# A change to a kernel

A Trainium2 kernel in raw Bass for eight cores. Each change is traced through the code before it is run; then its result is given, and at the end why.

## The inputs

From the reference program:

~~~python
D_MODEL = 1024
BATCH = 1
SEQ = 1024
DEPTH = 1
MEM_LEN = 256
MIX_WIDTH = D_MODEL
SGU_WIDTH = MIX_WIDTH // 2
SGU_GROUPS = 4
SGU_GROUP_DIM = SGU_WIDTH // SGU_GROUPS
CHUNK = 128
SB_WIDTH = MIX_WIDTH - SGU_WIDTH
SB_HEAD_DIM = 64
SB_HEADS = SB_WIDTH // SB_HEAD_DIM
Q_BLOCK = 128
XA_HEADS = 4
XA_HEAD_DIM = D_MODEL // XA_HEADS
D_FF = ((8 * D_MODEL // 3 + 127) // 128) * 128
IN_COLS = 2 * SGU_WIDTH + 3 * SB_WIDTH
EPS = 1e-6
kernel_name = "hybrid_sgu_stickbreaking_macaron_block"
_drawn_inputs = setup_inputs
def setup_inputs(seed: int = 0) -> dict:
    key = jax.random.key(seed)
    ks = iter(jax.random.split(key, 40))
    L, D, F = DEPTH, D_MODEL, D_FF
    def nrm(shape, scale):
        return jax.random.normal(next(ks), shape, jnp.float32) * scale
    def gain(shape):
        return 1.0 + nrm(shape, 0.02)
    return {
        "x": nrm((BATCH, SEQ, D), 1.0),
        "mem": nrm((BATCH, MEM_LEN, D), 1.0),
        "ffn1_pre_g": gain((L, D)),
        "ffn1_post_g": gain((L, D)),
        "ffn1_w_gate": nrm((L, D, F), D ** -0.5),
        "ffn1_w_up": nrm((L, D, F), D ** -0.5),
        "ffn1_w_down": nrm((L, F, D), F ** -0.5),
        "mix_pre_g": gain((L, D)),
        "mix_post_g": gain((L, D)),
        "w_in": nrm((L, D, IN_COLS), D ** -0.5),
        "sgu_norm_g": gain((L, SGU_GROUPS, SGU_GROUP_DIM)),
        "sgu_norm_b": nrm((L, SGU_GROUPS, SGU_GROUP_DIM), 0.02),
        "sgu_w_s": nrm((L, SGU_GROUPS, CHUNK, CHUNK), CHUNK ** -0.5),
        "sgu_b_s": 1.0 + nrm((L, SGU_GROUPS, CHUNK), 0.02),
        "sgu_out_g": gain((L, SGU_WIDTH)),
        "sb_out_g": gain((L, SB_WIDTH)),
        "w_out": nrm((L, MIX_WIDTH, D), MIX_WIDTH ** -0.5),
        "xa_pre_g": gain((L, D)),
        "xa_post_g": gain((L, D)),
        "mem_norm_g": gain((L, D)),
        "xa_w_q": nrm((L, D, XA_HEADS * XA_HEAD_DIM), D ** -0.5),
        "xa_w_kv": nrm((L, D, 2 * XA_HEADS * XA_HEAD_DIM), D ** -0.5),
        "xa_w_o": nrm((L, XA_HEADS * XA_HEAD_DIM, D), (XA_HEADS * XA_HEAD_DIM) ** -0.5),
        "ffn2_pre_g": gain((L, D)),
        "ffn2_post_g": gain((L, D)),
        "ffn2_w_gate": nrm((L, D, F), D ** -0.5),
        "ffn2_w_up": nrm((L, D, F), D ** -0.5),
        "ffn2_w_down": nrm((L, F, D), F ** -0.5),
        "final_norm_g": gain((L, D)),
    }
def setup_inputs(seed=0):
    import zlib
    import numpy as np
    out = dict(_drawn_inputs(seed))
    spreads = {}
    factors = {'ffn1_pre_g': 3.788,
     'ffn1_post_g': 5.889,
     'mix_pre_g': 3.41,
     'mix_post_g': 4.324,
     'sgu_norm_g': 8.0,
     'sgu_norm_b': 22.224,
     'sgu_b_s': 7.769,
     'sgu_out_g': 6.225,
     'sb_out_g': 5.747,
     'xa_pre_g': 5.025,
     'xa_post_g': 19.06,
     'mem_norm_g': 3.277,
     'ffn2_pre_g': 86.186,
     'ffn2_post_g': 176.425,
     'final_norm_g': 20.539}
    for name, (base, spread) in spreads.items():
        noise = np.random.default_rng([zlib.crc32(name.encode()), seed]).standard_normal(out[name].shape)
        drawn = base * np.exp(spread * noise) if base else spread * noise
        out[name] = __import__('jax').numpy.asarray(drawn.astype(out[name].dtype))
    for name, factor in factors.items():
        out[name] = (out[name] * factor).astype(out[name].dtype)
    return out
~~~

## The kernel

This version passes the check below. Parts that the changes do not touch are left out, as marked.

~~~python
from contextlib import ExitStack
import concourse.bass as bass
from concourse import mybir
ACT = mybir.ActivationFunctionType
ALU = mybir.AluOpType
AX = mybir.AxisListType
F32 = mybir.dt.float32
F32R = mybir.dt.float32r
BF16 = mybir.dt.bfloat16
CORES = 8
P = 128
BANK = 512
EPS = 1e-6
MASKED = -1e30
def build(nc, a, out):
    S, D = a["x"].shape
    M = a["mem"].shape[1]
    FF = a["ffn1_w_gate"].shape[2]
    G, CH = a["sgu_w_s"].shape[1:3]
    SW = a["sgu_out_g"].shape[1]
    GD = SW // G
    SBW = a["sb_out_g"].shape[1]
    HD = 64
    SBH = SBW // HD
    XHEADS = 4
    XHD = D // XHEADS
    NT = S // P
    OWN = NT - 1
    NK = D // P
    NM = M // P
    NF = FF // P
    CHUNKS = NF // 2
    UNITS = 2 * CHUNKS
    PAIRS = NT // 2
    SLOT = 2 * D
    HALF = S // 2
    COLS = 256
    K_GROUPS = 2 * SBW // P
    XK_BLOCKS = D // COLS
    U_COLS, VG_COLS, Q_COLS = 0, SW, 2 * SW
    K_COLS, V_COLS = 2 * SW + SBW, 2 * SW + 2 * SBW
    assert S == D == 1024 and NF % 2 == 0 and CH == P and GD == P and HALF == BANK == SW == SBW and NM == 2
# ... lines 43 to 48 stand in the diff
            return ctx.enter_context(nc.semaphore(name))
        def sems(stage, *names):
            return {n: sem(f"{stage}_{n}") for n in names}
        def sb(name, shape, dt=F32):
            return ctx.enter_context(nc.sbuf_tensor(name, shape, dt))
# ... lines 54 to 72 stand in the diff
        ws_t, = overlay(("ws_t", [P, G, P], F32))
        square_out = sb("square_out", [P, D], BF16)
        probs_t, = overlay(("probs_t", [P, D], F32))
# ... lines 76 to 83 stand in the diff
            ("m_hi", [P, NK, M], F32R), ("m_lo", [P, NK, M], F32R))
        ring_gh, _, ring_i = overlay(("ring_gh", [P, 2, 2, SLOT], F32), ("past_gh", [P, 2 * SLOT], F32),
                                     ("ring_i", [P, 2, SLOT], F32))
        ring_gh_r, _, ring_i_r = overlay(("ring_gh_r", [P, 2, 2, SLOT], F32R), ("past_gh_r", [P, 2 * SLOT], F32R),
# ... lines 88 to 93 stand in the diff
        ring_j, xq_row, xq_t, probs = overlay(
            ("ring_j", [P, 2, SLOT], F32), ("xq_row", [P, D], F32), ("xq_t", [P, NK, P], F32),
            ("probs", [P, XHEADS, M], F32))
        ring_j_r, own_gate, own_hid, own_hid_hi, own_hid_lo = overlay(
            ("ring_j_r", [P, 2, SLOT], F32R), ("own_gate", [P, 2, COLS], F32), ("own_hid", [P, 2, COLS], F32),
            ("own_hid_hi", [P, 2, COLS], F32R), ("own_hid_lo", [P, 2, COLS], F32R))
        y = sb("y", [P, NT, D])
        h_own = y[:, OWN, :]
        v_sb, = overlay(("v_sb", [P, NT, SBW], F32))
        ring_k, = overlay(("ring_k", [P, 2, SLOT], F32))
        ring_k_r, = overlay(("ring_k_r", [P, 2, SLOT], F32R))
        hid_ring, = overlay(("hid_ring", [P, 2, 2, S], F32))
        hid_ring_r = sb("hid_ring_r", [P, 2, 2, S], F32R)
        product_1, sum_2, sum_3 = overlay(("product_1", [P, HALF], F32), ("sum_2", [P, HALF], F32),
                                          ("sum_3", [P, HALF], F32))
        normed = sb("normed", [P, 2, D])
        projected = normed[:, 1, :]
        b12_raw, = overlay(("b12_raw", [P, 2, BANK], F32))
        gain_post = sb("gain_post", [P, D])
        gain_pre = sb("gain_pre", [P, D])
        ps = ctx.enter_context(nc.psum_tensor("ps", [P, 8, BANK], F32))
        def bank(b, n=1):
            return ps[:, b:b + n, :].rearrange("p b c -> p (b c)")
        def turn_bank(t):
            return bank(4 + 2 * (t % 2), 2)
        x_in = a["x"]
        hid_dram = nc.dram_tensor("hid_scratch", [CHUNKS, P, 2, S], F32, kind="Internal").ap()
        RIGHTS = ("b11", "b22", "t1", "t2", "t3", "t4", "b21")
        RIGHT_OF = {1: "b11", 2: "b21", 3: "b22", 4: "t4", 5: "t1", 6: "t2", 7: "t3"}
        SUM_OF = {5: 0, 6: 1, 7: 2, 3: 3}
        BANK_OF = {1: 1, 6: 1, 7: 1, 4: 1, 5: 2, 3: 2, 2: 0}
        GATHER_START = (1, 2, 5)
        products = [(1, 1)]
        for u in range(1, UNITS):
            products += [(u, 2), (u, 6), (u, 5), (u, 7)] + [(u + 1, 1)] * (u + 1 < UNITS) + [(u, 4), (u, 3)]
# ... lines 129 to 138 stand in the diff
                return block_sums[:, SUM_OF[p], :].rearrange("p (k c) -> p k c", c=P)
            k, c = {1: (0, 0), 2: (1, 0), 4: (1, 1)}[p]
            return unit_block(u, c, k)
        def unit_block(u, c, k):
            whole = unit_raw[:, u % 2, :].rearrange("p (k c) -> p k c", c=2 * P)
            return whole[:, k * NK // 2:(k + 1) * NK // 2, c * P:(c + 1) * P]
        def by_tiles(x):
            return x.rearrange("p (k c) -> p k c", c=P)
# ... lines 147 to 153 stand in the diff
        def first_bank(g, t):
            return bank(((2, 6), (2, 3))[g][t])
# ... lines 156 to 162 stand in the diff
        def t_place(p):
            return t_raw[:, (p + 1) % 2]
        FIRST = NT % GROUP
        GROUPS = [list(range(FIRST))] + [list(range(t, t + GROUP)) for t in range(FIRST, NT, GROUP)]
        PLACE = {t: (g, j) for g, tiles in enumerate(GROUPS) for j, t in enumerate(tiles)}
        def down_bank(g, j):
            return 6 - 2 * j if g == 0 else 2 * j
        def value_bank(t):
            return t % 4
        def hid_part(n, part, r=True):
            g = n // CHUNKS
            width = 2 * len(GROUPS[g]) * P
            return (hid_ring_r if r else hid_ring)[:, n % 2, part, 0:width]
        ring_mem = {"A": (ring_a[:, 0, :], ring_a_r[:, 1, :], ring_a_r[:, 0, :]),
                    "I": (ring_i[:, 0, :], ring_i_r[:, 1, :], ring_i_r[:, 0, :]),
                    "J": (ring_j[:, 0, :], ring_j_r[:, 1, :], ring_j_r[:, 0, :]),
                    "K": (ring_k[:, 0, :], ring_k_r[:, 1, :], ring_k_r[:, 0, :])}
        for j, name in enumerate("DEF"):
            ring_mem[name] = (ring_def[:, j, 0, :], ring_def_r[:, j, 1, :], ring_def_r[:, j, 0, :])
        for j, name in enumerate("GH"):
            ring_mem[name] = (ring_gh[:, j, 0, :], ring_gh_r[:, j, 1, :], ring_gh_r[:, j, 0, :])
        def block_cols(name, c0):
            w = a[name][0].rearrange("(k p) c -> p k c", p=P)
            half = NK // 2
            return lambda dst: [(dst.rearrange("p (k c) -> p k c", c=COLS)[:, i * half:(i + 1) * half, :],
                                 w[:, i * half:(i + 1) * half, c0:c0 + COLS]) for i in range(2)]
        def block_rows(name, k0, c0):
            w = a[name][0].rearrange("(k p) c -> p k c", p=P)
            return lambda dst: [(dst.rearrange("p (k c) -> p k c", c=BANK)[:, 2 * i:2 * i + 2, :],
                                 w[:, k0 + 2 * i:k0 + 2 * i + 2, c0:c0 + BANK]) for i in range(2)]
        def block_gate_up(k0, j):
            def parts(dst):
                dst = dst.rearrange("p (k g c) -> p k g c", g=2, c=COLS)
                return [(dst[:, :, i, :], a[f"ffn2_w_{n}"][0].rearrange("(k p) c -> p k c", p=P)
                         [:, k0:k0 + 4, j * COLS:(j + 1) * COLS]) for i, n in enumerate(("gate", "up"))]
            return parts
        def block_down(j):
            w = a["ffn2_w_down"][0].rearrange("(f p) c -> p f c", p=P)
            return lambda dst: [(dst[:, f * D:(f + 1) * D], w[:, 2 * j + f, :]) for f in range(2)]
        def block_first_down(i):
            w = a["ffn1_w_down"][0].rearrange("(f p) c -> p f c", p=P)
            return lambda dst: [(dst[:, f * D:(f + 1) * D], w[:, 2 * i + f, :]) for f in range(2)]
        stream = []
        def put(*blocks):
            stream.extend(blocks)
            return len(stream) - len(blocks)
        def both_halves(name, c0):
            return [block_rows(name, 4 * s, c0) for s in range(2)]
        N_FIRST_DOWN = put(*[block_first_down(i) for _ in GROUPS for i in range(CHUNKS)])
        N_V = put(*both_halves("w_in", V_COLS))
        N_K = put(*[block_cols("w_in", K_COLS + b * COLS) for b in range(SBW // COLS)])
        N_Q = put(*both_halves("w_in", Q_COLS))
        N_VG = put(*both_halves("w_in", VG_COLS))
        N_U = put(*both_halves("w_in", U_COLS))
        N_MK = [put(block_cols("xa_w_kv", 0)), put(block_cols("xa_w_kv", COLS))]
        N_MV = [put(*both_halves("xa_w_kv", D))]
        N_WO = put(*both_halves("w_out", 0), *both_halves("w_out", BANK))
        N_MK += [put(block_cols("xa_w_kv", b * COLS)) for b in range(2, XK_BLOCKS)]
        N_XQ = put(*both_halves("xa_w_q", 0), *both_halves("xa_w_q", BANK))
        N_MV.append(put(*both_halves("xa_w_kv", D + BANK)))
        N_XO = put(*both_halves("xa_w_o", 0), *both_halves("xa_w_o", BANK))
        N_GU = [put(block_gate_up(0, 0), block_gate_up(4, 0))]
        N_DOWN = []
        for j in range(CHUNKS):
            if j + 1 < CHUNKS:
                N_GU.append(put(block_gate_up(0, j + 1), block_gate_up(4, j + 1)))
            N_DOWN.append(put(block_down(j)))
        POOL_EARLY = [N_MK[1], N_MV[0], N_MV[0] + 1]
        POOL_LATE = N_DOWN[1:-1]
        POOL_SPLITS = POOL_EARLY + POOL_LATE
        places = list(("DGFEH" + "DAFE" * N_V)[:N_V] + "DA" + "FEDA" * 3 + "FEGHJK" + "DAFEGHJKDA"
                      + "FEGHIJKDA" * len(stream))
        places = places[:len(stream)]
        PREVIOUS = [max((m for m in range(n) if places[m] == places[n]), default=None) for n in range(len(stream))]
        USE = [places[:n].count(places[n]) for n in range(len(stream))]
        def ring_raw(n):
            return ring_mem[places[n]][0]
        def ring_hi(n):
            return ring_mem[places[n]][1]
        def ring_lo(n):
# ... lines 243 to 255 left out
        norm0 = sems("norm0", *PRE, "turned", "b_hi", "b_lo", "b12", "t_raw", "t_hi", "t_lo", "t_last")
# ... lines 257 to 264 left out
        mem_full = sem("mem_full")
        ffn = sems("ffn", "first_hi", "first_lo", "first", "left_hi", "left_lo", "sums", "product", "p1", "u2", "u3", "c11",
                   "c22", "c12", "gate", "hid", "stored", "hid_hi", "hid_lo", "down")
        mix = sems("mix", "v", "v_done", "k", "k_done", "q_done", "vg", "u", "bn", "stats", "rstd", "centred", "gained",
                   "vn", "mixed", "out_a", "const", "ws_raw", "masked", "ws_turned", "ws", "padded", "q_turned", "q_full")
        sb_att = sems("sb", "z", "beta", "keep", "suffix", "attn", "turned", "attn_t", "av")
        xkv = sems("xkv", "k", "k_done", "v", "v_done")
        xatt = sems("xatt", "q_done", "q_turned", "q_full", "logits", "max", "neg", "probs", "recip", "scaled", "turned",
                    "probs_t", "o", "o_hi", "o_full")
        out_rows = [sem(f"out_rows{cb}") for cb in range(2)]
        ffn2 = sems("ffn2", "half", "gate", "hid", "turned", "hid_hi", "hid_full")
        stored_out = sem("stored_out")
        block = ctx.enter_context(nc.Block())
        def last_tile_done(t):
            g, _ = PLACE[t]
            if t == GROUPS[g][-1]:
                return ring_used, (g + 1) * CHUNKS
            return ffn["down"], t - g + 1
        def value_done(t):
            return (ring_used, N_V + 2) if t == OWN else (mix["v"], t + 1)
        EARLY_KEYS = 4
        def mem_key_bank(j):
            return 7 if j < EARLY_KEYS else 6 + j % 2
        def mem_value_bank(cb, t):
            return (7, 3)[t] if cb == 0 else t
        @block.sync
        def _(sp):
            def x_tile_load(n):
                if n >= 4:
                    sp.wait_ge(norm0["normed"], n - 3)
                t = X_ORDER[n]
                sp.dma_start(x_rows[:, n % 4, :], x_in[t * P:(t + 1) * P, :]).then_inc(x_tile[n % 4], 16)
            def unit_load(u):
                if u == 2:
                    sp.wait_ge(ffn["first"], len(FIRST_PARTS))
                elif u > 2:
                    sp.wait_ge(ffn["left_lo"], NUMBER[u - 2, 4] + 1)
                    sp.wait_ge(ffn["sums"], 4 * (u - 2))
                w = a[f"ffn1_w_{('gate', 'up')[u % 2]}"][0].rearrange("(k p) c -> p k c", p=P)
                dst = unit_raw[:, u % 2, :].rearrange("p (k c) -> p k c", c=2 * P)
                for i in range(2):
                    k = slice(i * NK // 2, (i + 1) * NK // 2)
                    sp.dma_start(dst[:, k, :], w[:, k, u // 2 * 2 * P:(u // 2 + 1) * 2 * P]).then_inc(unit_full[u % 2], 16)
            def hid_store(i):
                sp.wait_ge(ffn["hid"], 4 * (i + 1))
                sp.dma_start(hid_dram[i], hid_out[:, :, :]).then_inc(ffn["stored"], 16)
            x_tile_load(0)
            sp.dma_start(gain_pre[:, :], a["ffn1_pre_g"].broadcast_to((P, D))).then_inc(norm0["gains"], 16)
            for n in range(1, 4):
                x_tile_load(n)
            unit_load(0)
            for n in range(4, NT):
                x_tile_load(n)
            unit_load(1)
            sp.dma_start(sgu_bc[:, 0, :], a["sgu_norm_g"][0].rearrange("(o g) d -> o (g d)", o=1)
                         .broadcast_to((P, SW))).then_inc(mix["const"], 16)
            sp.dma_start(sgu_bc[:, 1, :], a["sgu_norm_b"][0].rearrange("(o g) d -> o (g d)", o=1)
                         .broadcast_to((P, SW))).then_inc(mix["const"], 16)
            sp.dma_start(small[:, 0:G], a["sgu_b_s"][0].rearrange("g t -> t g"),
                         allow_slow_non_contiguous=True).then_inc(mix["const"], 16)
            for u in range(2, UNITS):
                unit_load(u)
                if u % 2 == 1:
                    hid_store(u // 2 - 1)
            def ring_load(n):
                if PREVIOUS[n] is not None:
                    sp.wait_ge(ring_used, PREVIOUS[n] + 1)
                for dst, src in stream[n](ring_raw(n)):
                    sp.dma_start(dst, src).then_inc(ring_full[places[n]], 16)
            def hid_load(n):
                g, i = divmod(n, CHUNKS)
                tiles = GROUPS[g]
                if n >= 2:
                    sp.wait_ge(ring_used, n - 1)
                src = hid_dram[i][:, :, tiles[0] * P:(tiles[-1] + 1) * P]
                sp.dma_start(hid_part(n, 0, False).rearrange("p (f t) -> p f t", f=2), src).then_inc(hid_full[n % 2], 16)
            sp.wait_ge(ffn["left_lo"], NUMBER[UNITS - 1, 4] + 1)
            sp.wait_ge(ffn["sums"], 4 * (UNITS - 1))
            ring_load(0)
            sp.wait_ge(ffn["product"], NUMBER[UNITS - 1, 2] + 1)
            hid_load(0)
            hid_load(1)
            ring_load(1)
            sp.wait_ge(ffn["product"], len(products) - LEFTS // 2)
            ring_load(2)
            sp.wait_ge(ffn["product"], len(products))
            ring_load(3)
            ring_load(4)
            hid_load(2)
            ring_load(5)
            hid_load(3)
            hid_store(CHUNKS - 1)
            hid_load(4)
            sp.wait_ge(ffn["stored"], 16 * CHUNKS)
            ring_load(6)
            for n in range(5, N_V):
                hid_load(n)
                ring_load(n + 2)
            first_g = places.index("G", N_K)
            ring_load(N_K)
            sp.wait_ge(norm1["normed"], NT - 1)
            sp.dma_start(ws_raw[:, :, :], a["sgu_w_s"][0].rearrange("g t s -> t g s")).then_inc(mix["ws_raw"], 16)
            sp.wait_ge(norm1["h"], NT)
            sp.dma_start(resid_a[:, :, :], a["mem"][0].rearrange("(t p) d -> p t d", p=P)).then_inc(mem_full, 16)
            for n in range(N_K + 1, first_g):
                ring_load(n)
            sp.wait_ge(sb_att["av"], SBH)
            for n in range(first_g, len(stream)):
                if n == places.index("I"):
                    sp.wait_ge(ring_used, N_MV[1] + 2)
                ring_load(n)
            for cb in range(2):
                at = slice(cb * BANK, (cb + 1) * BANK)
                sp.wait_ge(out_rows[cb], 1)
                sp.dma_start(out[:, at], projected[:, at]).then_inc(stored_out, 16)
            sp.wait_ge(stored_out, 32)
        CONSTANT_STEPS = 7
        own_steps = [CONSTANT_STEPS]
        def after(pool, op):
            own_steps[0] += 1
            op.then_inc(own_result, 1)
            pool.wait_ge(own_result, own_steps[0])
        def rstd_y(pool, s, t, width=D, n=None):
            pool.wait_ge(s["sum_y"], (t if n is None else n) + 1)
            after(pool, pool.tensor_scalar(sums[:, t:t + 1], sums[:, t:t + 1], 1.0 / width, EPS, ALU.mult, ALU.add))
            pool.tensor_tensor(rstd[:, t:t + 1], sums[:, t:t + 1], half_pow[:, 0:1], ALU.pow).then_inc(s["rstd_y"], 1)
        def rstd_h(pool, s, t, width=D, n=None):
            col = slice(NT + t, NT + t + 1)
            pool.wait_ge(s["sum_h"], (t if n is None else n) + 1)
            after(pool, pool.tensor_scalar(sums[:, col], sums[:, col], 1.0 / width, EPS, ALU.mult, ALU.add))
            pool.tensor_tensor(rstd[:, col], sums[:, col], half_pow[:, 0:1], ALU.pow).then_inc(s["rstd_h"], 1)
        @block.gpsimd
        def _(pool):
            pool.memset(half_pow[:, :], -0.5).then_inc(own_result, 1)
            pool.memset(ident[:, :], 0.0).then_inc(own_result, 1)
            pool.memset(ident_bf[:, :], 0.0).then_inc(own_result, 1)
            pool.memset(causal_neg[:, :], 0.0).then_inc(own_result, 1)
            pool.wait_ge(own_result, 4)
            for m in (ident, ident_bf):
                pool.affine_select(out=m[:, :], in_=m[:, :], compare_op=ALU.not_equal, fill=1.0, base=0,
                                   pattern=[[-1, P]], channel_multiplier=1).then_inc(own_result, 1)
            pool.affine_select(out=causal_neg[:, :], in_=causal_neg[:, :], compare_op=ALU.is_gt, fill=MASKED,
                               base=0, pattern=[[-1, P]], channel_multiplier=1).then_inc(own_result, 1)
            def block_sum(u, m):
                a11, a12, a21, a22 = (unit_block(u, c, k) for c in range(2) for k in range(2))
                s1, s2, s3, s4 = (by_tiles(block_sums[:, n, :]) for n in range(4))
                dst, x, z, op = ((s1, a21, a22, ALU.add), (s2, s1, a11, ALU.subtract),
                                 (s3, a11, a21, ALU.subtract), (s4, a12, s2, ALU.subtract))[m]
                if m == 0:
                    pool.wait_ge(unit_full[u % 2], 32 * (u // 2 + 1))
                if u > 1:
                    pool.wait_ge(ffn["left_lo"], NUMBER[u - 1, (5, 6, 7, 3)[m]] + 1)
                if m in (1, 3):
                    pool.wait_ge(ffn["sums"], 4 * (u - 1) + m)
                pool.tensor_tensor(dst, x, z, op).then_inc(ffn["sums"], 1)
            def x_sums(p):
                at = slice(p * P, (p + 1) * P)
                for m, name in enumerate(("t1", "t2", "t3", "t4")):
                    pool.wait_ge(norm0["t_hi"], 4 * p + m + 1)
                    pool.tensor_tensor(right(name, 1)[:, :, at], by_tiles(t_place(p)[:, m, :]),
                                       right(name, 0)[:, :, at].bitcast(F32), ALU.subtract).then_inc(norm0["t_lo"], 1)
            for n in range(4):
                rstd_h(pool, norm0, n)
            for b in range(2):
                pool.wait_ge(ffn["first_hi"], b + 1)
                pool.tensor_tensor(by_tiles(first_left(b, 1)), unit_block(0, b // 2, b % 2),
                                   by_tiles(first_left(b, 0).bitcast(F32)), ALU.subtract).then_inc(ffn["first_lo"], 1)
            for p in range(PAIRS - 1):
                for n in range(2 * p + 4, min(2 * p + 6, NT)):
# ... lines 434 to 458 left out
            pool.tensor_tensor(var, var, half_pow[:, 0:G], ALU.pow).then_inc(mix["rstd"], 1)
# ... lines 460 to 466 left out
            def own_rstd(k, col, summed, done):
# ... lines 468 to 472 left out
                pool.tensor_tensor(rstd[:, col:col + 1], both, half_pow[:, 0:1], ALU.pow).then_inc(own_norm[done], 1)
# ... lines 474 to 482 left out
        def _(act):
# ... lines 484 to 501 left out
            def x_square(n):
                act.wait_ge(x_tile[n % 4], 16 * (n // 4 + 1))
                square_sum(x_rows[:, n % 4, :], NT + n, norm0["sum_h"], n + 1)
            def x_blocks(p):
# ... lines 506 to 511 left out
                if p >= 2:
                    act.wait_ge(norm0["b_lo"], blocks_done(1))
                    act.wait_ge(norm0["t_raw"], 4 * (p - 1))
# ... lines 515 to 517 left out
                if p % 2:
# ... lines 519 to 523 left out
                    act.activation(b12_pairs(b12_split[:, 0]), b12_raw_pairs, ACT.Copy).then_inc(norm0["b_hi"], 1)
            def x_sums(p):
                at = slice(p * P, (p + 1) * P)
                for m, name in enumerate(("t1", "t2", "t3", "t4")):
                    act.wait_ge(norm0["t_raw"], 4 * p + m + 1)
                    act.activation(right(name, 0)[:, :, at], by_tiles(t_place(p)[:, m, :]), ACT.Copy)\
                       .then_inc(norm0["t_hi"], 1)
            def first_gate(part):
                g, t = FIRST_PARTS[part]
                act.wait_ge(ffn["first"], part + 1)
                act.activation(gate_act[:, :, g * 2 * P:(g + 1) * 2 * P].rearrange("p (c t) x -> p t c x", t=2)[:, t],
                               first_bank(g, t).rearrange("p (c x) -> p c x", c=2), ACT.Silu).then_inc(ffn["gate"], 1)
            def next_left_hi(q):
                u, p = products[q]
                if q >= LEFTS:
                    act.wait_ge(ffn["product"], q - LEFTS + 1)
                elif left_slot(q) == LEFTS // 2:
# ... lines 541 to 569 left out
            def gate_in_place(c, i, quarter):
                act.wait_ge(ffn[c], 2 * i)
                act.activation(gate_act[:, quarter, :], gate_act[:, quarter, :], ACT.Silu).then_inc(ffn["gate"], 1)
# ... lines 573 to 581 left out
            for q, (u, p) in enumerate(products):
                act.wait_ge(ffn["product"], q + 1)
# ... lines 584 to 595 left out
                if q + AHEAD < len(products):
                    next_left_hi(q + AHEAD)
                i = u // 2
                if u % 2 == 0:
                    if p == 6:
                        gate_in_place("c11", i, 0)
                    if p == 4:
                        gate_in_place("c22", i, 3)
                        act.wait_ge(ffn["hid"], 4 * i - 1)
                        act.activation(gate_act[:, 2, :], unit_bank(u, p), ACT.Silu).then_inc(ffn["gate"], 1)
                    if p == 3:
                        gate_in_place("c12", i, 1)
                if q == len(products) - 4:
                    next_hi(0)
                elif q == len(products) - 3:
# ... lines 611 to 613 left out
                elif q == len(products) - 2:
# ... lines 615 to 631 left out
            for n in range(N_V):
# ... lines 633 to 644 left out
                if n == 4:
                    act.wait_ge(ffn["left_lo"], len(products))
# ... lines 647 to 673 left out
            for idx in range(K_GROUPS):
# ... lines 675 to 677 left out
                act.activation(k_t[:, idx // 2, h * HALF:(h + 1) * HALF], bank(idx % 4), ACT.Copy).then_inc(mix["k_done"], 1)
# ... lines 679 to 733 left out
            def mem_values(cb, t):
                act.wait_ge(*((ring_used, N_MV[cb] + 2) if t else (xkv["v"], cb + 1)))
                act.activation(mem_v[:, t, cb * BANK:(cb + 1) * BANK], bank(mem_value_bank(cb, t)), ACT.Copy)\
                   .then_inc(xkv["v_done"], 1)
            def half_hi(s, n):
                cb = n % 2
                act.wait_ge(s["turned"], n + 1)
                act.activation(act_hi[:, cb * NK // 2:(cb + 1) * NK // 2, :],
                               bank(4 + cb).rearrange("p (k c) -> p k c", c=P), ACT.Copy).then_inc(s["x_hi"], 1)
            def own_square_y(k, cb, sem, done):
                act.wait_ge(sem, done)
                square_sum(bank(cb), Y_COL + 2 * k + cb, own_norm["sum_y"], 2 * k + cb + 1, BANK)
            def own_square_h(k, cb):
                act.wait_ge(own_norm["h"], 2 * k + cb + 1)
                square_sum(h_own[:, cb * BANK:(cb + 1) * BANK], H_COL + 2 * k + cb, own_norm["sum_h"], 2 * k + cb + 1, BANK)
# ... lines 749 to 774 left out
            for cb in range(2):
                act.wait_ge(ring_used, N_XQ + 2 * cb + 2)
                act.activation(xq_row[:, cb * BANK:(cb + 1) * BANK], bank(2 + cb), ACT.Copy, scale=rstd_n)\
# ... lines 778 to 788 left out
            for cb in range(2):
                act.wait_ge(xatt["o"], cb + 1)
                act.activation(act_hi[:, cb * NK // 2:(cb + 1) * NK // 2, :],
# ... lines 792 to 828 left out
            act.activation(projected[:, BANK:D], normed[:, 0, BANK:D], ACT.Copy,
                           scale=rstd[:, H_COL + 2 * NORM4:H_COL + 2 * NORM4 + 1]).then_inc(out_rows[1], 1)
        @block.vector
        def _(dve):
# ... lines 833 to 846 left out
            def x_normed(n):
# ... lines 848 to 850 left out
                dve.scalar_tensor_tensor(normed[:, n % 2, :], x_rows[:, n % 4, :], rstd[:, NT + n:NT + n + 1],
# ... lines 852 to 857 left out
            def x_sums(p):
# ... lines 859 to 864 left out
                dve.tensor_tensor(t1, b12_raw[:, p % 2, :], b11, ALU.subtract).then_inc(norm0["t_raw"], 1)
                dve.wait_ge(norm0["t_raw"], 4 * p + 1)
                dve.tensor_tensor(t2, b22, t1, ALU.subtract).then_inc(norm0["t_raw"], 1)
                dve.tensor_tensor(t3, b22, b12_raw[:, p % 2, :], ALU.subtract).then_inc(norm0["t_raw"], 1)
                dve.wait_ge(norm0["t_raw"], 4 * p + 2)
                dve.tensor_tensor(t4, b21, t2, ALU.subtract).then_inc(norm0["t_raw"], 1)
# ... lines 871 to 873 left out
            def x_lo_odd(p):
                x_lo_block(p, "b22", 2, X_BANKS[2 * p + 1][1])
                if p % 2:
                    dve.wait_ge(norm0["b_hi"], blocks_done(p))
                    dve.tensor_tensor(b12_pairs(b12_split[:, 1]), b12_raw_pairs, b12_pairs(b12_split[:, 0]).bitcast(F32),
# ... lines 879 to 920 left out
            QUARTER = {2: (0, "c11", product_1, "p1"), 7: (3, "c22", sum_3, "u3"), 3: (1, "c12", sum_2, "u2")}
            HID_ORDER = {2: 0, 7: 1, 4: 2, 3: 3}
            for q, (u, p) in enumerate(products):
                i, is_up = divmod(u, 2)
                if p in HID_ORDER:
                    quarter = QUARTER[p][0] if p in QUARTER else 2
                    c, t = divmod(quarter, 2)
                    hid = hid_out[:, c, t * HALF:(t + 1) * HALF]
                    gate = gate_act[:, quarter, :]
# ... lines 930 to 933 left out
                    dve.wait_ge(ffn["product"], q + 1)
                if p in QUARTER:
                    _, done, part, part_done = QUARTER[p]
                    dve.wait_ge(ffn[part_done], u)
                    total = unit_bank(u, 5 if p == 7 else p)
                    dve.tensor_tensor(hid if is_up else gate, part[:, :], total, ALU.add).then_inc(ffn[done], 1)
# ... lines 940 to 946 left out
                if q + AHEAD < len(products):
                    next_left_lo(q + AHEAD)
                if len(products) - 3 <= q < len(products) - 1:
                    next_lo(q - len(products) + 3)
                    hid_lo(q - len(products) + 3)
# ... lines 952 to 1058 left out
            def half_lo(s, n):
                cb = n % 2
                at = slice(cb * NK // 2, (cb + 1) * NK // 2)
# ... lines 1062 to 1064 left out
            def own_scaled(k, cb, weight):
                at = slice(cb * BANK, (cb + 1) * BANK)
# ... lines 1067 to 1071 left out
            def own_residual(k):
# ... lines 1073 to 1082 left out
                halves = [(cb, slice(cb * BANK, (cb + 1) * BANK)) for cb in range(2)]
# ... lines 1084 to 1105 left out
            half = NK // 2
# ... lines 1107 to 1127 left out
            for cb in range(2):
                at = slice(cb * BANK, (cb + 1) * BANK)
# ... lines 1130 to 1170 left out
            dve.tensor_scalar(projected[:, 0:BANK], normed[:, 0, 0:BANK],
# ... lines 1172 to 1176 left out
        def turn(pe, s, t):
            pe.wait_ge(s["normed"], t + 1)
            for k in range(NK):
                mm = pe.transpose(turn_bank(t)[:, k * P:(k + 1) * P], normed[:, t % 2, k * P:(k + 1) * P], ident[:, :])
            mm.then_inc(s["turned"], 1)
        def rows_part(pe, b, src_hi, src_lo, s, w_hi_, w_lo_, at):
            for k in range(4):
                kk = 4 * s + k
                mm = split3(pe, bank(b), src_hi[:, kk, at], src_lo[:, kk, at], w_hi_[:, k * BANK:(k + 1) * BANK],
                            w_lo_[:, k * BANK:(k + 1) * BANK], s == 0 and k == 0, s == 1 and k == 3)
            return mm
        def cols_group(pe, dst, n, c, src_hi, src_lo, at):
            for k in range(NK):
                w = slice(k * COLS + c * P, k * COLS + (c + 1) * P)
                mm = split3(pe, dst, ring_hi(n)[:, w], ring_lo(n)[:, w], src_hi[:, k, at], src_lo[:, k, at],
                            k == 0, k == NK - 1)
            return mm
        @block.tensor
        def _(pe):
            pe.wait_ge(own_result, CONSTANT_STEPS)
            def turn_x(n):
                pe.wait_ge(norm0["normed"], n + 1)
                if n in (4, 5, 6):
                    pe.wait_ge(norm0["t_raw"], (4, 8, 8)[n - 4])
# ... lines 1201 to 1204 left out
                for k in range(NK):
                    h, c = divmod(k, NK // 2)
# ... lines 1207 to 1209 left out
            def first_unit(part):
                g, t = FIRST_PARTS[part]
# ... lines 1212 to 1220 left out
                for c in range(2):
                    for kk in range(NK):
                        h, k = divmod(kk, NK // 2)
                        if (h, t) == (0, 1):
                            rh, rl = (b12_split[:, part, k, :] for part in range(2))
                        else:
                            rh, rl = (right(f"b{h + 1}{t + 1}", part)[:, k, at] for part in range(2))
                        lh, ll = (first_left(2 * c + h, part)[:, k * P:(k + 1) * P] for part in range(2))
                        mm = split3(pe, first_bank(g, t)[:, c * 2 * P:(c + 1) * 2 * P], lh, ll, rh, rl, kk == 0, kk == NK - 1)
# ... lines 1230 to 1240 left out
            pe.wait_ge(norm0["t_raw"], 4 * PAIRS)
            for q, (u, p) in enumerate(products):
# ... lines 1243 to 1263 left out
                for k in range(NK // 2):
                    at = slice(k * P, (k + 1) * P)
                    mm = split3(pe, unit_bank(u, p), left_hi(q)[:, at], left_lo(q)[:, at], right(RIGHT_OF[p], 0)[:, k, :],
                                right(RIGHT_OF[p], 1)[:, k, :], p in GATHER_START and k == 0,
                                k == NK // 2 - 1, p != 2)
                mm.then_inc(ffn["product"], 1)
            def split_ready(n):
                pe.wait_ge(*split_done(n))
            def turn_norm1(t):
# ... lines 1273 to 1275 left out
                for k in range(NK):
# ... lines 1277 to 1279 left out
            for n in range(N_V):
# ... lines 1281 to 1285 left out
                for j, t in enumerate(tiles):
# ... lines 1287 to 1291 left out
                    for h in range(2):
                        for f in range(2):
                            at = slice(f * D + h * BANK, f * D + (h + 1) * BANK)
# ... lines 1295 to 1319 left out
            for idx in range(K_GROUPS):
# ... lines 1321 to 1328 left out
                mm = cols_group(pe, bank(idx % 4), N_K + b, n // 2, x_hi, x_lo, slice(h * HALF, (h + 1) * HALF))
# ... lines 1330 to 1356 left out
            def scores(n):
# ... lines 1358 to 1367 left out
                for c in range(0, S, BANK):
                    pe.matmul(z[:, c:c + BANK], q[:, n // 2, :], k_t[:, n // 2, c:c + BANK], start=True, stop=c + BANK < S)
# ... lines 1370 to 1427 left out
            def turn_half(s, n):
                cb = n % 2
                pe.wait_ge(s["normed"], n + 1)
                for k in range(NK // 2):
                    at = slice(cb * BANK + k * P, cb * BANK + (k + 1) * P)
# ... lines 1433 to 1451 left out
            for cb in range(2):
                pe.wait_ge(xatt["q_done"], cb + 1)
                for k in range(BANK // P):
                    at = slice(cb * BANK + k * P, cb * BANK + (k + 1) * P)
                    mm = pe.transpose(bank(4 + cb)[:, k * P:(k + 1) * P], xq_row[:, at], ident[:, :])
                mm.then_inc(xatt["q_turned"], 1)
            pe.wait_ge(xkv["k_done"], NK)
            for cb in range(2):
                pe.wait_ge(xatt["q_full"], cb + 1)
                for h in (2 * cb, 2 * cb + 1):
                    for c in range(2):
                        mm = pe.matmul(bank(6, 2)[:, h * M:(h + 1) * M], xq_t[:, 2 * h + c, :], mem_k[:, 2 * h + c, :],
                                       start=c == 0, stop=c == 1)
                mm.then_inc(xatt["logits"], 1)
            pe.wait_ge(own_norm["scaled"], 2 * NORM2 + 2)
            mem_values(1, 0)
            for cb in range(2):
                for h in (2 * cb, 2 * cb + 1):
                    pe.wait_ge(xatt["scaled"], h + 1)
                    for m in range(NM):
                        at = slice((h % 2 * NM + m) * P, (h % 2 * NM + m + 1) * P)
                        mm = pe.transpose(bank(4 + cb)[:, at], probs[:, h, m * P:(m + 1) * P], ident[:, :])
                mm.then_inc(xatt["turned"], 1)
            mem_values(1, 1)
            for cb in range(2):
                pe.wait_ge(xatt["probs_t"], cb + 1)
                pe.wait_ge(xkv["v_done"], NM * (cb + 1))
                for k in range(cb * NK // 2, (cb + 1) * NK // 2):
                    h = k // (NK // XHEADS)
                    for m in range(NM):
                        mm = pe.matmul(bank(2, 2)[:, k * P:(k + 1) * P], mem_v[:, m, k * P:(k + 1) * P],
                                       probs_t[:, (h * NM + m) * P:(h * NM + m + 1) * P], start=m == 0, stop=m == NM - 1)
                mm.then_inc(xatt["o"], 1)
            for cb in range(2):
                own_rows(cb, N_XO + 2 * cb, act_hi, act_lo, whole, xatt["o_full"])
            turn_half(own_norm, 2 * NORM3)
            turn_half(own_norm, 2 * NORM3 + 1)
            def own_gate_up(j, s):
                n = N_GU[j] + s
                split_ready(n)
                if j == 0:
                    pe.wait_ge(own_norm["x_full"], 2 * NORM3 + s + 1)
                if s == 0 and j >= 2:
                    pe.wait_ge(ffn2["hid"], j - 1)
                rows_part(pe, 2 + j % 2, act_hi, act_lo, s, ring_hi(n), ring_lo(n), whole).then_inc(ring_used, 1)
            def own_down(j, halves=(0, 1)):
                n = N_DOWN[j]
                split_ready(n)
                pe.wait_ge(ffn2["hid_full"], j + 1)
                for cb in halves:
                    for f in range(2):
                        at = slice(f * D + cb * BANK, f * D + (cb + 1) * BANK)
                        tokens = slice(f * P, (f + 1) * P)
                        mm = split3(pe, bank(cb), own_hid_hi[:, j % 2, tokens], own_hid_lo[:, j % 2, tokens],
                                    ring_hi(n)[:, at], ring_lo(n)[:, at], j == 0 and f == 0, j == CHUNKS - 1 and f == 1)
                    if cb == 0 and j == CHUNKS - 1:
                        mm.then_inc(ffn2["half"], 1)
                if cb == 1:
                    mm.then_inc(ring_used, 1)
            def turn_hidden(j):
                pe.wait_ge(ffn2["hid"], j + 1)
                if j >= 2:
                    pe.wait_ge(ffn2["hid_full"], j - 1)
                for f in range(2):
                    at = slice(f * P, (f + 1) * P)
                    mm = pe.transpose(bank(4 + j % 2)[:, at], own_hid[:, j % 2, at], ident[:, :])
                mm.then_inc(ffn2["turned"], 1)
            for s in range(2):
                own_gate_up(0, s)
            for j in range(CHUNKS - 1):
                own_gate_up(j + 1, 0)
                turn_hidden(j)
                own_gate_up(j + 1, 1)
                if j + 2 < CHUNKS:
                    own_down(j)
            own_down(CHUNKS - 2, (0,))
            turn_hidden(CHUNKS - 1)
            own_down(CHUNKS - 2, (1,))
            own_down(CHUNKS - 1)
_INS = ["x", "mem", "ffn1_pre_g", "ffn1_post_g", "ffn1_w_gate", "ffn1_w_up", "ffn1_w_down", "mix_pre_g",
        "mix_post_g", "w_in", "sgu_norm_g", "sgu_norm_b", "sgu_w_s", "sgu_b_s", "sgu_out_g", "sb_out_g", "w_out",
        "xa_pre_g", "xa_post_g", "mem_norm_g", "xa_w_q", "xa_w_kv", "xa_w_o", "ffn2_pre_g", "ffn2_post_g",
        "ffn2_w_gate", "ffn2_w_up", "ffn2_w_down", "final_norm_g"]
def kernel(**inputs):
    import numpy as _np
# ... lines 1537 to 1543 stand in the diff
        if name == "x":
            v = v[0]
        arrays[f"in_{name}"] = v
        args[name] = nc.dram_tensor(f"in_{name}", v.shape, _mybir.dt.from_np(v.dtype), kind="ExternalInput").ap()
    tokens, width = arrays["in_x"].shape
    rows = tokens // CORES
    out = nc.dram_tensor("out_0", (rows, width), _mybir.dt.float32, kind="ExternalOutput").ap()
    build(nc, args, out)
    in_maps = []
    for c in range(CORES):
        seen = (c + 1) * rows
        x = _np.zeros((tokens, width), arrays["in_x"].dtype)
        x[tokens - seen:] = arrays["in_x"][:seen]
        in_maps.append({**arrays, "in_x": x})
    r = _run(nc, in_maps, core_ids=list(range(CORES)))
    return _np.concatenate([r.results[c]["out_0"] for c in range(CORES)], axis=0)[None]
~~~

## The check

Each version is built for the chip and then run in the instruction-level simulator with its race detector on. The run must end, and the outputs must be finite and agree with the reference within bounds. A version can fail by a data race, a semaphore race, a deadlock, NaN or inf, wrong values, a read of memory that it has not written, or a refusal by the build. The simulator fills memory that was never written with NaN and refuses most reads of bytes that still belong to an earlier tile.

## Change 1, to the kernel above

~~~diff
--- before.py
+++ after.py
@@ -43,6 +43,10 @@
     own = slice(OWN * P, S)
     LEFTS, AHEAD = 8, 5
     GROUP = 3
+    RIGHT_STEP = ((0, 4, 8, 12, 2, 6, 10), (0, 4, 8, 12, 14, 16, 24))
+    LEFT_STEP = ((0, 2, 4, 6, 8, 10, 12, 14), (0, 4, 8, 12, 2, 6, 16, 24))
+    LINE = 16
+    RIGHT_PAD, LEFT_PAD = 14 * 2 * LINE, 2 * LEFTS * 2 * LINE
     ctx = ExitStack()
     with ctx:
         def sem(name):
@@ -54,19 +58,19 @@
         def overlay(*tensors):
             with ExitStack() as place:
                 return [place.enter_context(nc.sbuf_tensor(n, shape, dt)) for n, shape, dt in tensors]
-        half_pow = sb("half_pow", [P, 8])
         unit_raw, left_ring, gate_act, hid_out, block_sums = overlay(
-            ("unit_raw", [P, 2, SLOT], F32), ("left_ring", [P, LEFTS, 2, BANK], F32R), ("gate_act", [P, 4, HALF], F32),
+            ("unit_raw", [P, 2, SLOT], F32), ("left_ring", [P, 2 * LEFTS * BANK + LEFT_PAD], F32R), ("gate_act", [P, 4, HALF], F32),
             ("hid_out", [P, 2, S], F32), ("block_sums", [P, 4, BANK], F32))
-        b12_split, _, x_rows, _, _, t_raw = overlay(
+        b12_split, _, x_rows, _, _, _, t_raw = overlay(
             ("b12_split", [P, 2, NK // 2, 2 * P], F32R), ("past_b12", [P, SLOT], F32), ("x_rows", [P, 4, D], F32),
-            ("at_f", [P, 2, SLOT], F32), ("at_gate", [P, 4, HALF], F32), ("t_raw", [P, 2, 4, BANK], F32))
+            ("at_f", [P, 2, SLOT], F32), ("past_left", [P, LEFT_PAD], F32), ("at_gate", [P, 4, HALF], F32), ("t_raw", [P, 2, 4, BANK], F32))
         ring_def, ring_a, resid_a = overlay(
             ("ring_def", [P, 3, 2, SLOT], F32), ("ring_a", [P, 2, SLOT], F32), ("resid_a", [P, 2, D], F32))
         _, mem_v = overlay(("at_mem_v", [P, 4, 2, SLOT], F32), ("mem_v", [P, NM, D], F32))
         ring_def_r = sb("ring_def_r", [P, 3, 2, SLOT], F32R)
         ring_a_r = sb("ring_a_r", [P, 2, SLOT], F32R)
         at_resid = sb("at_resid", [P, SLOT])
+        sb("past_resid", [P, LEFT_PAD])
         ident = sb("ident", [P, P])
         ident_bf = sb("ident_bf", [P, P], BF16)
         causal_neg = sb("causal_neg", [P, P], BF16)
@@ -76,8 +80,9 @@
         sgu_bc = sb("sgu_bc", [P, 2, SW])
         sums = sb("sums", [P, 4 * NT])
         rstd = sb("rstd", [P, 4 * NT])
+        half_pow = sb("half_pow", [P, 8])
         small = sb("small", [P, 96])
-        rights, = overlay(("rights", [P, 7, 2, NK // 2, HALF], F32R))
+        rights, = overlay(("rights", [P, 14 * SLOT + RIGHT_PAD], F32R))
         beta, keep, suffix, attn_t, mem_k, act_hi, act_lo, m_hi, m_lo = overlay(
             ("beta", [P, 3, S], F32), ("keep", [P, 2, S], F32), ("suffix", [P, S], F32), ("attn_t", [P, 2, S], F32),
             ("mem_k", [P, NK, M], F32), ("act_hi", [P, NK, P], F32R), ("act_lo", [P, NK, P], F32R),
@@ -88,6 +93,7 @@
                                          ("ring_i_r", [P, 2, SLOT], F32R))
         x_hi = sb("x_hi", [P, NK, S], F32R)
         x_lo = sb("x_lo", [P, NK, S], F32R)
+        sb("past_x", [P, RIGHT_PAD])
         k_t, u_row, vg_row, q_row, q_even, q_odd, ws_raw = overlay(
             ("k_t", [P, SBW // P, S], F32), ("u_row", [P, SW], F32), ("vg_row", [P, SW], F32), ("q_row", [P, SBW], F32),
             ("q_even", [P, SBW // P, P], F32), ("q_odd", [P, SBW // P, P], F32), ("ws_raw", [P, G, P], F32))
@@ -129,10 +135,13 @@
         NUMBER = {p: q for q, p in enumerate(products)}
         def left_slot(q):
             return (q + LEFTS // 2 - len(products)) % LEFTS
+        def left_place(slot, part):
+            at = (2 * slot + part) * (BANK + 2 * LINE) + LEFT_STEP[part][slot]
+            return left_ring[:, at:at + BANK]
         def left_hi(q):
-            return left_ring[:, left_slot(q), 0, :]
+            return left_place(left_slot(q), 0)
         def left_lo(q):
-            return left_ring[:, left_slot(q), 1, :]
+            return left_place(left_slot(q), 1)
         def left_raw(q):
             u, p = products[q]
             if p in SUM_OF:
@@ -147,7 +156,9 @@
         def unit_bank(u, p):
             return bank(3 * ((u + 1) % 2) + BANK_OF[p])
         def right(name, part):
-            return rights[:, RIGHTS.index(name), part, :, :]
+            n = RIGHTS.index(name)
+            at = (2 * n + part) * (SLOT + 2 * LINE) + RIGHT_STEP[part][n]
+            return rights[:, at:at + SLOT].rearrange("p (k c) -> p k c", c=HALF)
         X_ORDER = [t for p in range(PAIRS) for t in (p, p + PAIRS)]
         X_BANKS = ((0, 1), (2, 3), (4, 5), (6, 7), (0, 1), (3, 7), (4, 5), (3, 6))
         FIRST_PARTS = [(g, t) for g in range(PAIRS // 2) for t in ((1, 0) if g == 0 else (0, 1))]
@@ -156,7 +167,7 @@
         def blocks_done(p):
             return 3 * (p + 1) + (p + 1) // 2
         def first_left(b, part):
-            return left_ring[:, LEFTS // 2 + b, part, :]
+            return left_place(LEFTS // 2 + b, part)
         def b12_pairs(x):
             return x.rearrange("p k (j c) -> p j k c", c=P)
         b12_raw_pairs = b12_raw[:, :, :].rearrange("p j (k c) -> p j k c", c=P)
@@ -1537,7 +1548,7 @@
     import concourse.bacc as _bacc
     from concourse import mybir as _mybir
     from concourse.bass_utils import run_bass_kernel_spmd as _run
-    nc = _bacc.Bacc("TRN2", target_bir_lowering=False, num_devices=CORES)
+    nc = _bacc.Bacc("TRN2", target_bir_lowering=False, num_devices=CORES, dynamic_dma_scratch_size=8192)
     arrays, args = {}, {}
     for name in _INS:
         v = _np.ascontiguousarray(inputs[name])
~~~

### Trace

1. The diff, hunk by hunk.
 - Constants: `RIGHT_STEP`, `LEFT_STEP`, `LINE = 16`, `RIGHT_PAD` = 14·2·16 = 448 words, `LEFT_PAD` = 2·8·2·16 = 512 words.
 - Overlays: `left_ring` becomes flat with 8192 + 512 words. `past_left` (512 words) goes between `at_f` and `at_gate`. `past_resid` is added after `at_resid`.
 - `half_pow` moves behind `rstd`, and `rights` becomes flat with 28672 + 448 words.
 - `past_x` (448 words) is added after `x_lo`.
 - `left_hi`, `left_lo` and `first_left` go through `left_place`. `right` computes its own offset.
 - `dynamic_dma_scratch_size=8192` is passed to the builder.
 - No wait, increment or semaphore changes.

2. Are the new slices in bounds and disjoint?
 - Left pitch is 544 words. The last slice is (slot 7, part 1): 15·544 + 24 = 8184, ending at 8696 of 8704. The most negative step change is -6 (slot 4, 8 to 2), so neighbours stay at least 538 words apart for 512-word slices.
 - Right pitch is 2080 words. The last start is 13·2080 + 24 = 27064, ending at 29112 of 29120. The worst step change is 12 to 2, which leaves 2070 for 2048.
 - Both rings are disjoint in themselves. Every offset is a whole number of 4-byte words, which the Trainium skill's page on SBUF (operand start alignment) accepts for this dtype.

3. How do the overlays sit? `overlay` enters its tensors in order and closes the stack on return, so each list starts at one common base, called X. In bytes from X:
 - First list: `unit_raw` 0–16384, `left_ring` 16384–51200, `gate_act` 51200–59392, `hid_out` 59392–67584, `block_sums` 67584–75776.
 - Second list: `b12_split` 0–8192, `past_b12` to 16384, `x_rows` 16384–32768, `at_f` to 49152, `past_left` to 51200, `at_gate` to 59392, `t_raw` 59392–75776.
 - Third list, unchanged: ring D 0–16384, E 16384–32768, F 32768–49152, A 49152–65536, `resid_a` 65536–73728.
 - The persistent tensors `ring_def_r`, `ring_a_r`, `at_resid` and `past_resid` end at 75776, so the longer first list does not reach what is allocated behind it.

4. Does `x_rows` meet `first_left`, which uses slots 4 to 7? Slot 4 part 0 starts at word 8·544 + 8 = 4360, byte 16384 + 17440 = 33824. `x_rows` ends at 32768, so they do not meet. `t_raw` still covers `hid_out` plus `block_sums` exactly.

5. The right side, in bytes from its base Y. With `past_x`, `y` is at 67328–100096 and `hid_ring` at 100096–116480; `rights` ends at 116480.
 - b11 lies in 0–16512, so ring G (0–16384) touches only b11. G is loaded after `sp.wait_ge(ffn["product"], NUMBER[UNITS - 1, 2] + 1)`. The list issues (21,1) before (21,2), and b11 is the right operand of p = 1 only. G is closed by that wait.
 - b21 starts at (12·2080 + 10)·4 = 99880, and t4's low part ends at (11·2080 + 16 + 2048)·4 = 99776. `hid_ring` therefore overlaps only b21, whose last reader is (21,2). `hid_load(0)` and `hid_load(1)` come after that same wait.
 - H (16384–32768) reaches b11's tail and b22. It is loaded after `sp.wait_ge(ffn["product"], len(products))`, which closes it.

6. Now the left ring against E, F and A, which did not move. D_FF = 2816, so NF = 22, CHUNKS = 11 and UNITS = 22. The list holds 1 + 20·7 + 6 = 147 products. `left_slot(q)` = (q + 4 - 147) mod 8: q = 139..142 use slots 4..7, and q = 143..146 use slots 0..3. Product 146 is (21,3), in slot 3.

7. F is place 2 of "DGFEH…". SP does `sp.wait_ge(ffn["product"], len(products) - LEFTS // 2)`, a wait for 143, and then `ring_load(2)`. A value of 143 means products 0..142 are done, so slots 4..7 are free. Products 143..146, reading slots 0..3, may still be running. Formerly slots 0..3 filled exactly 16384–32768, which is E, and F began where slot 4 began. Does that boundary still hold?

8. Slot 3 part 1 starts at word 7·544 + 12 = 3820 and ends at 4332. F starts at (32768 - 16384)/4 = word 4096 of `left_ring`. Words 4096 to 4331, 236 words or 944 bytes per partition, belong to both `left_lo(146)` and the raw half of F (`ring_def[:, 2, 0, :]`). Slot 3 part 0 ends at 6·544 + 6 + 512 = 3782, so only the low part is hit.

9. Does another wait hold the F load back? In `ring_load(2)`, `PREVIOUS[2]` is None because this is the first F, so no `ring_used` wait is issued. The earlier SP waits (`left_lo` of (21,4), `sums`, product (21,2)) all concern earlier products. `block_first_down` writes `dst[:, f * D:(f + 1) * D]`, and its f = 0 transfer covers F's first 1024 words, including the shared 236. Nothing there waits for 147.

10. Does product 146 read those words? The loop calls `split3(pe, unit_bank(u, p), left_hi(q)[:, at], left_lo(q)[:, at], ..., p != 2)` with `at` running over k·128. Slot words 276 to 511 are shared, so k = 2 (from word 276), and k = 3 wholly, of `left_lo` are affected. The body of `split3` is not printed. The product list and the separate `next_left_lo` split show the low operand being supplied for p = 3, and `mm.then_inc(ffn["product"], 1)` comes only after the loop. So a DMA write and a TensorE read of the same bytes have no order between them. The DVE write of that low part, by `next_left_lo(q + AHEAD)` at q = 141, comes after its visible wait on product 141, close to the moment of the load.

11. Could timing hide it? The DMA is released when product 142 ends, and four further products follow before the read finishes. The Trainium skill's DMA page gives about 2 µs fixed cost plus the transfer, and the order it offers a kernel author is a semaphore wait. No such wait separates these two, and the overwritten words would also spoil the sum for unit 21.

12. Remaining places.
 - E loads after 147 products, so slots 0..3 are done.
 - Slot 7 part 1 reaches 49120–51168, into A. `ring_load(6)` comes after all products and after the wait on `ffn["stored"]` for 16·CHUNKS.
 - `half_pow` is still written by the memset under the same name before use.
 - Growth is 3840 bytes while the scratch request is 8192, so space gives no visible refusal.

13. Weighing. The right-hand shifts close on their waits and the spacers line up. The left pitch pushes slot 3's low part past the E/F boundary, while the F load still waits only for product 143. The forecast is an unordered DMA write into `left_ring` bytes that the last product reads; wrong values would only follow from it.

Verdict before the run: it fails with a data race (chance of passing: 5 in 100).

### Result

The version failed with a data race.

~~~text
RaceCondition: Single-core race (core 0)
WRITE(ring_def) without proper synchronization with prior op WRITE(left_ring) which is DVE instruction #293, but this WRITE is only synchronized with DVE instructions through #290. The current op is SDMA packets on HWDGE queue of SP (qSPDynamicHW) engines 0,1,2,3,4,5,6,7,8,9,10,11,12,13,14,15 (#72 on engine 0).
Prior Instruction I-3229 : DVE TensorTensor wait:S[ffn_left_hi]>=147 out=[dt.float32r@left_ring_set+3820:[[8704, 128], [1, 512]]] in=[dt.float32@block_sums_set+1536:[[2048, 128], [1, 512]], dt.float32@left_ring_set+3270:[[8704, 128], [1, 512]]] op=AluOpType.subtract  update:S[ffn_left_lo]++1
Current Instruction I-181 :  SP DMACopy wait:S[ffn_product]>=143 out=[dt.float32@ring_def_set+8192:[[12288, 128], [1, 1024]]] in=[dt.float32@in_ffn1_w_down_set+524288:[[1024, 128], [1, 1024]]] queue=qSPDynamicHW mode=Copy oob_is_err=True cce_op=AluOpType.bypass single_packet=False ant_dge_precooked=True  update:S[ring_full_F]+=16
~~~

## Trying a fix

Steps 7 to 10 found this fault: DVE #293 is the write of `left_lo(146)` at word 3820, and `ring_load(2)` waits only for product 143. A repair is to hold F until product 147; the padded ring cannot fit slots 0 to 3 before F.

~~~diff
--- before.py
+++ after.py
@@ -357,7 +357,6 @@
             hid_load(1)
             ring_load(1)
-            sp.wait_ge(ffn["product"], len(products) - LEFTS // 2)
+            sp.wait_ge(ffn["product"], len(products))
             ring_load(2)
-            sp.wait_ge(ffn["product"], len(products))
             ring_load(3)
             ring_load(4)
~~~

A count of 147 follows the last TensorE read of slot 3, which itself follows the DVE write, so F's first transfer is ordered after both. Loads keep their order and counts. The new risk is a deadlock, if a left-out line makes product 146 depend on F's split; its operands are prepared at q = 141, so this is unlikely. Another overlap could still show, but the traced boundaries on both sides close. Chance of passing: 87 in 100.

The patched version passed the check.

The pass confirms that a wait for 147 orders F's load behind both writer and reader of slot 3's low part; the patched version was not run on a chip. It cures the fault. For F's first transfer it adds no surplus order, since product 146 is the last and reads those bytes. F's second transfer starts at word 5120 of `left_ring`, past slot 3, so 143 was enough for it; it is held until 147 as well because both transfers are issued behind the one wait. It gives up only F's overlap with products 143 to 146. That TensorE waits for the split is guessed, as that wait is left out. No other printed place needs mending.

## Why change 1 failed

The rule is from the message: overlapping writes by an engine and a DMA need synchronization. It names the write/write pair; product 146's TensorE read of the same bytes is unordered too.

In the passing kernel geometry protected the early load: slots 0 to 3 filled exactly E's 16384 bytes, and F began at slot 4.

A chip would be exposed too: the code lets the DMA land before or after the split. Either F's weights or product 146's operand can be spoiled (not run).

The trace in hindsight. The forecast before the run was right. Step 8 decided it, together with the wait for 143 in step 7. One remark in step 9 is false: the earlier SP waits do not all concern earlier products. The wait on `ffn["sums"]` for `4 * (UNITS - 1)`, which is 84, also covers unit 21's fourth block sum, the raw operand of product 146. It orders that Pool sum and not the DVE split that reads it, so the step's conclusion stands.

Step 10 puts the TensorE read first and treats the DVE split as a further access; the message reports the DVE split against the DMA. Both lie on the same bytes and the same missing order. That step rests partly on the left-out body of `split3`.

The result settles the doubt in step 11: the detector objects whatever the timing. The patched version bears out that the other spacers and waits in steps 5 and 12 satisfy the check.

To carry over. When a change pads or restrides a buffer overlaid by other tensors, recompute which slots each overlay now covers, and check every early load whose wait was chosen for the old slot boundary.
